# A change to a kernel

A Trainium2 kernel in raw Bass. Each change is traced through the code before it is run; then its result is given, and at the end why.

## The inputs

From the reference program:

~~~python
D_MODEL = 1024
BATCH = 1
SEQ = 512
DEPTH = 1
HEAD_DIM = 64
ATTN_SCALE = HEAD_DIM ** -0.5
SWA_Q_HEADS = 8
SWA_KV_HEADS = 2
SWA_GROUP = SWA_Q_HEADS // SWA_KV_HEADS
SWA_WINDOW = 128
SWA_BLOCK = 128
MOBA_HEADS = 8
MOBA_BLOCK = 256
MOBA_TOPK = 3
MOBA_Q_CHUNK = 32
NUM_BUCKETS = 32
MAX_EXACT = NUM_BUCKETS // 2
MAX_DISTANCE = 2048
N_ATTN_HEADS = SWA_Q_HEADS + MOBA_HEADS
SWA_Q_W = SWA_Q_HEADS * HEAD_DIM
SWA_KV_W = SWA_KV_HEADS * HEAD_DIM
MOBA_W = MOBA_HEADS * HEAD_DIM
N_BRANCHES = 2
IN_WIDTHS = (SWA_Q_W, SWA_KV_W, SWA_KV_W, MOBA_W, MOBA_W, MOBA_W, D_MODEL, D_MODEL)
IN_TOTAL = SWA_Q_W + 2 * SWA_KV_W + 3 * MOBA_W + N_BRANCHES * D_MODEL
D_FF = 4 * D_MODEL
N_MOD = 6
RMS_EPS = 1e-6
DEPTH_2 = 2
N_EVEN = (DEPTH_2 + 1) // 2
N_ODD = DEPTH_2 // 2
MIX_W = D_MODEL
A_WIDTH = MIX_W // 2
A_GROUPS = 8
A_GDIM = A_WIDTH // A_GROUPS
CHUNK = 128
B_WIDTH = MIX_W // 2
B_HEADS = 8
B_HDIM = B_WIDTH // B_HEADS
QBLOCK = 128
C_HEADS = 4
C_V = MIX_W // C_HEADS
def setup_inputs(seed=0):
    out = dict(first_inputs(seed))
    for name, value in second_inputs(seed + 1).items():
        if name != "x":
            out[name + "_2"] = value
    return out
def setup_inputs(seed=0):
    import zlib
    import numpy as np
    out = dict(_drawn_inputs(seed))
    spreads = {}
    factors = {'norm1_g': 7.591,
     'norm2_g': 2.879,
     'attn_sinks': 64.0,
     'sg_ln_g_2': 4.029,
     'sg_ln_b_2': 8.0,
     'sb_q_norm_g_2': 6.675,
     'sb_k_norm_g_2': 6.704,
     'od_conv_b_2': 8.0,
     'od_i_b_2': 64.0,
     'od_out_norm_g_2': 3.662}
    for name, (base, spread) in spreads.items():
        noise = np.random.default_rng([zlib.crc32(name.encode()), seed]).standard_normal(out[name].shape)
        drawn = base * np.exp(spread * noise) if base else spread * noise
        out[name] = jnp.asarray(drawn.astype(out[name].dtype))
    for name, factor in factors.items():
        out[name] = (out[name] * factor).astype(out[name].dtype)
    return out
~~~

## The kernel

This version passes the check below. Parts that the changes do not touch are left out, as marked.

~~~python
from contextlib import ExitStack
import numpy as np
import concourse.bass as bass
from concourse import mybir
P = 128
S = 512
KT = 8
F32 = mybir.dt.float32
F32R = mybir.dt.float32r
ALU = mybir.AluOpType
ACT = mybir.ActivationFunctionType
AX = mybir.AxisListType.X
NEG = -1.0e30
# ... lines 14 to 17 left out
COLS = {}
_at = 0
for _name, _n in (("ada_b", 48), ("norm1", 8), ("norm2", 8), ("final", 8), ("mix0", 8), ("mix1", 8),
                  ("mlp0", 8), ("mlp1", 8), ("sinks", 8), ("qn", 1), ("kn", 1), ("convw", 32), ("convb", 8),
                  ("ong", 8), ("ib", 1), ("fb", 1)):
    COLS[_name] = (_at, _at + _n)
    _at += _n
NPAR = _at
CC = {"ident": (0, 128), "ones": (128, 256), "bd": (256, 384), "U": (384, 512), "tri": (512, 640),
# ... lines 27 to 34 stand in the diff
        plan += [f, ("ada", 16 + 2 * n), ("ada", 17 + 2 * n)]
    plan += [("gb", n) for n in range(8)]
    plan += [("br", n) for n in range(8)] + [("wo", n) for n in range(8)]
    def mlp(tag):
# ... lines 39 to 53 left out
def build(nc, W, X, CV, PAR, CON, OH, LNG, LNB, SGB, SGW, RB, OUT):
    scr = nc.dram_tensor("bias_scratch", (16, 640), F32)
    plan = chunk_plan()
    engines = ("sync", "scalar", "vector", "gpsimd", "tensor")
    queue = {e: [] for e in engines}
    count, waited, sems = {}, {}, {}
    with ExitStack() as ctx:
        def sb(name, shape, dt=F32):
            return ctx.enter_context(nc.sbuf_tensor(name, shape, dt))
        def put(eng, fn, waits, sem, by=1):
            for t in waits:
                if t is not None and waited.get((eng, t[0]), 0) < t[1]:
                    waited[(eng, t[0])] = t[1]
                    queue[eng].append(("w", t))
            if sem is None:
                queue[eng].append(("i", fn, None, 0))
                return None
            if sem not in sems:
                sems[sem] = ctx.enter_context(nc.semaphore(sem))
            count[sem] = count.get(sem, 0) + by
            queue[eng].append(("i", fn, sem, by))
            return (sem, count[sem])
        def pe(fn, waits=(), sem=None):
            return put("tensor", fn, waits, sem)
        def act(fn, waits=(), sem="act"):
            return put("scalar", fn, waits, sem)
        def dve(fn, waits=(), sem="dve"):
            return put("vector", fn, waits, sem)
        def pool(fn, waits=(), sem="pool"):
            return put("gpsimd", fn, waits, sem)
        def dma(fn, sem, waits=(), eng="sync"):
            return put(eng, fn, waits, sem, 16)
# ... lines 86 to 89 left out
        XT = sb("XT", [P, KT, S])
        par = sb("par", [P, NPAR])
        con = sb("con", [P, NCON])
        mod = sb("mod", [P, 48])
        gs = sb("gs", [P, 24])
        TMP = sb("TMP", [P, 4, S])
        CSB = sb("CSB", [P, 1024])
        SQ = sb("SQ", [P, S])
# ... lines 98 to 100 left out
        bank_free = [()] * 8
        def ps(b, lo=0, hi=S):
            return PSB[b][:, lo:hi]
        def pc(name, j=0):
            return par[:, COLS[name][0] + j:COLS[name][0] + j + 1]
# ... lines 106 to 110 left out
            def take(self, *shape):
                n = 1
                for d in shape:
                    n *= d
                v = ARENA[:, self.at:self.at + n]
                self.at += n
                assert self.at <= ARENA_N, self.at
                if len(shape) == 2:
                    v = v.rearrange("p (a b) -> p a b", b=shape[1])
                if len(shape) == 3:
                    v = v.rearrange("p (a b c) -> p a b c", b=shape[1], c=shape[2])
                return v
        def r32(ap):
            return ap.bitcast(F32)
        nchunk = len(plan)
        split_ids = [i for i, (k, _) in enumerate(plan) if k != "ada"]
        split_no = {i: n for n, i in enumerate(split_ids)}
        raw_free = [None] * NRAW
        raw_tok = [None] * nchunk
# ... lines 130 to 136 stand in the diff
                state["dma"] += 1
                r = i % NRAW
                raw_tok[i] = dma(lambda e, i=i, r=r: e.dma_start(RAW[:, r, :], W[i]), f"raw{r}", [raw_free[r]])
        def release(i, tok):
# ... lines 141 to 157 left out
        def take(key):
            i = state["next"]
            assert plan[i] == key, (plan[i], key)
            state["next"] += 1
            while key[0] != "ada" and state["split"] <= split_no[i]:
# ... lines 163 to 169 stand in the diff
        WIDE, NARROW = (0, 1, 4, 5), (0, 1)
        ring = {"n": 0, "banks": WIDE}
        def gbank():
            b = ring["banks"][ring["n"] % len(ring["banks"])]
# ... lines 174 to 179 stand in the diff
                run.append((i, split_no[i] % NHL, gbank(), rhs, evac))
            end = []
            for k in range(KT):
                if k == 5 and mid is not None:
                    mid()
                for i, s, b, rhs, _ in run:
                    hi, lo, tok = rhs(k)
                    wh, wl = WH[:, s, 128 * k:128 * k + 128], WL[:, s, 128 * k:128 * k + 128]
                    pe(lambda e, b=b, wh=wh, hi=hi, k=k: e.matmul(ps(b), wh, hi, start=(k == 0), stop=False),
                       [hl_tok[i], tok, *(bank_free[b] if k == 0 else ())])
                    pe(lambda e, b=b, wh=wh, lo=lo: e.matmul(ps(b), wh, lo, start=False, stop=False))
                    t = pe(lambda e, b=b, wl=wl, hi=hi, k=k: e.matmul(ps(b), wl, hi, start=False, stop=(k == KT - 1)),
                           (), "mm" if k == KT - 1 else None)
                    if k == KT - 1:
                        hl_free[s] = t
                        end.append(t)
            if end_ is not None:
                split_ahead()
                end_()
            for (_, _, b, _, evac), t in zip(run, end):
                bank_free[b] = evac(b, t)
            split_ahead()
        def vgemm(tag, c0, rhs, banks, evac):
            def part(c):
# ... lines 204 to 209 stand in the diff
                for tt in range(4):
                    b = banks[tt]
                    for kk in range(2):
                        k = 2 * c + kk
                        hi, lo, tok = rhs(k)
                        h1, l1 = hi[:, 128 * tt:128 * tt + 128], lo[:, 128 * tt:128 * tt + 128]
                        wh, wl = WH[:, s, 512 * kk:512 * kk + 512], WL[:, s, 512 * kk:512 * kk + 512]
                        pe(lambda e, b=b, k=k, h1=h1, wh=wh: e.matmul(ps(b), h1, wh, start=(k == 0), stop=False),
                           [hl_tok[i], tok, *(bank_free[b] if k == 0 else ())])
                        pe(lambda e, b=b, h1=h1, wl=wl: e.matmul(ps(b), h1, wl, start=False, stop=False))
                        last = k == KT - 1
                        t = pe(lambda e, b=b, l1=l1, wh=wh, last=last: e.matmul(ps(b), l1, wh, start=False, stop=last),
                               (), "mm" if (tt == 3 and kk == 1) or last else None)
                    done.append(t)
                hl_free[s] = t
                if c == 3:
                    for tt in range(4):
                        bank_free[banks[tt]] = evac(tt, banks[tt], done[tt])
                split_ahead()
            return [lambda c=c: part(c) for c in range(4)]
        def ada(j):
            i = take(("ada", j))
            r = i % NRAW
            c0 = COLS["ada_b"][0] + j
# ... lines 234 to 238 left out
        tmp_free = [()] * 4
# ... lines 240 to 245 left out
        ident = cc("ident")
        sq_state = {"t": None, "free": None}
        def square_in(k, tok):
# ... lines 249 to 253 left out
            tq = act(lambda e: e.activation(TMP[:, j, :], XT[:, k, :], ACT.Square), [tok, *tmp_free[j]], "sq")
            sq_state["t"] = dve(lambda e: e.tensor_tensor(SQ[:], SQ[:], TMP[:, j, :], ALU.add), [tq, sq_state["t"]], "ssq")
            tmp_free[j] = (sq_state["t"],)
        def token_sums(tiles, b, c0):
            for tt in range(4):
                for n, (ap, tok) in enumerate(tiles):
                    t = pe(lambda e, tt=tt, ap=ap, n=n: e.matmul(PSB[b][:, c0 + tt:c0 + tt + 1],
                                                                 ap[:, 128 * tt:128 * tt + 128], ones1,
                                                                 start=(n == 0), stop=(n == len(tiles) - 1)),
                           [tok, t_con, *bank_free[b]], "ss" if tt == 3 and n == len(tiles) - 1 else None)
            return t
# ... lines 265 to 286 left out
        def fold(k, tok, g, dst, waits):
            hi, lo = dst[0][:, k, :], dst[1][:, k, :]
            t2 = act(lambda e: e.activation(hi, XT[:, k, :], ACT.Identity, scale=g(k)), [tok, *waits], "n_hi")
# ... lines 290 to 292 left out
        def folded(out, g, dst, waits, then):
            def f(k, tok):
                out[k] = fold(k, tok, g, dst, waits())
                then(k, tok)
            return f
        def norm_x(trs, g, shift, dst, gtok, after):
            out = []
            for k in range(KT):
                j = tmp()
                t1 = dve(lambda e, j=j, k=k: e.scalar_tensor_tensor(TMP[:, j, :], XT[:, k, :], g(k), ps(7),
# ... lines 303 to 313 left out
        def split_psum(dst, k, after):
            def f(b, t):
                hi, lo = dst[0][:, k, :], dst[1][:, k, :]
                t2 = act(lambda e: e.activation(hi, ps(b), ACT.Copy), [t, after], "o_hi")
                t3 = dve(lambda e: e.tensor_tensor(lo, ps(b), r32(hi), ALU.subtract), [t2], "o_lo")
# ... lines 319 to 333 left out
        def mlp(tag, rhs, dst, gcol, xtok, t_read, then, scaled):
            for blk in range(4):
                hid = [None] * KT
                jobs = []
                for n in range(8):
                    def ev(b, t, n=n):
                        j = tmp()
                        hi, lo = dst[0][:, n, :], dst[1][:, n, :]
                        if scaled:
                            t1 = dve(lambda e: e.scalar_tensor_tensor(TMP[:, j, :], ps(b), 0.0, SQ[:], ALU.max, ALU.mult),
                                     [t, RS["t"], *tmp_free[j]], "rr")
                            t2 = act(lambda e: e.activation(TMP[:, j, :], TMP[:, j, :], ACT.Square), [t1], "sqr")
                        else:
                            t1 = act(lambda e: e.activation(TMP[:, j, :], ps(b), ACT.Relu), [t, *tmp_free[j]], "relu")
                            t2 = dve(lambda e: e.tensor_tensor(TMP[:, j, :], TMP[:, j, :], TMP[:, j, :], ALU.mult),
                                     [t1], "sqr")
                        t3 = act(lambda e: e.activation(hi, TMP[:, j, :], ACT.Copy), [t2, t_read], "h_hi")
# ... lines 351 to 357 left out
                for job in jobs[2 if blk == 0 else 0:]:
                    gemm(job)
                mlp_in["t"] = ("mm", count["mm"])
                for n in range(8):
                    gemm(((tag + "o", 8 * blk + n), lambda k: hid[k],
                          add_x(n, gcol, xtok, then if blk == 3 else None)))
                t_read = ("mm", count["mm"])
            return t_read
        t_csb = dma(lambda e: e.dma_start(CSB[:], bass.AP(CV.tensor, CV.offset, [[0, P], [1, 1024]])), "d_c",
# ... lines 367 to 373 stand in the diff
        ohm = ar.take(640)
        rbt = ar.take(16)
        vbias = ar.take(640)
        t_oh = dma(lambda e: e.dma_start(oh[0:32, :], OH[0:32]), "d_oh", eng="scalar")
        t_oh = dma(lambda e: e.dma_start(ohm[0:16, :], OH[32:48]), "d_oh", eng="scalar")
# ... lines 379 to 388 stand in the diff
            ada(8 + k)
# ... lines 390 to 396 stand in the diff
        bank_free[6] = (t,)
        t = act(lambda e: e.activation(nrs, nrs, ACT.Sqrt), [t], "sqrt")
        t = dve(lambda e: e.reciprocal(nrs, nrs), [t], "rs")
# ... lines 400 to 417 stand in the diff
        def h1(k):
            return h1t[k]
        for n, (lo, hi) in enumerate(((0, 512), (512, 640))):
            t = pe(lambda e, lo=lo, hi=hi, n=n: e.matmul(PSB[2 + n][0:16, 0:hi - lo], rbt[0:32, :], oh[0:32, lo:hi],
                                                         start=True, stop=True), [t_oh], "vb")
            t_v = dve(lambda e, lo=lo, hi=hi, n=n: e.tensor_tensor(vbias[0:16, lo:hi], PSB[2 + n][0:16, 0:hi - lo],
                                                                   ohm[0:16, lo:hi], ALU.add), [t, t_oh], "vb_sb")
            bank_free[2 + n] = (t_v,)
        t_scr = dma(lambda e: e.dma_start(scr.ap(), vbias[0:16, :]), "d_scr", [t_v], eng="gpsimd")
        ar = Arena()
        QA = ar.take(4, S)
# ... lines 429 to 434 left out
        ER = ar.take(3, 1280)
        PT = ar.take(2, 1280)
# ... lines 437 to 442 left out
        tq = {}
        def keep(name, n, dst):
            def f(b, t):
                r = act(lambda e: e.activation(dst, ps(b), ACT.Copy), [t, t_arena, t_xs_end], "ev")
# ... lines 447 to 454 stand in the diff
            tq["va"] = act(lambda e: e.activation(TMP[:, j_va, :], ps(b), ACT.Copy), [t, *tmp_free[j_va]], "ev")
            return (tq["va"],)
        gemm((("va", 0), h1, ev_va))
        t_vb = [None] * 4
        def ev_vb(tt, b, t):
            t_vb[tt] = act(lambda e: e.activation(VB[:, tt, :], ps(b), ACT.Copy), [t, t_arena], "ev")
            return (t_vb[tt],)
        for part in vgemm("vb", 0, h1, [2, 3, 4, 5], ev_vb):
# ... lines 463 to 466 left out
        tmp_free[j_va] = (t,)
        t_va = act(lambda e: e.activation(VA.rearrange("p a b -> p (a b)"), ps(6), ACT.Copy), [t, t_arena], "ev")
        bank_free[6] = (t_va,)
# ... lines 470 to 476 left out
        pt_free = [()] * 2
        sm_free = [()] * 3
        hs = {}
# ... lines 480 to 485 left out
        def softmax_block(q, z, i, psap, width, t_T, t_mm, off, init, t_init):
            E = ER[:, z, off:off + width]
# ... lines 488 to 490 left out
            t2 = act(lambda e: e.activation(E, E, ACT.Exp, bias=mn, scale=-1.0, accum_out=sm[:, z, 8 + i:9 + i]),
                     [t1], "exp")
            return t1, t2
        def swa_a(h, q, z):
            c, r0 = h % 4, 64 * (h // 4)
            t_T = load_bias(h, q, 256)
            for i in range(4):
# ... lines 498 to 505 left out
                if i % 2:
                    for ii in (i - 1, i):
                        w2 = 128 if ii == 0 else 256
                        t1, t2 = softmax_block(q, z, ii, ps(b, 256 * (ii % 2), 256 * (ii % 2) + w2), w2, t_T, t,
# ... lines 510 to 513 left out
        def swa_n(h, q, z):
# ... lines 515 to 520 left out
            for i in range(4):
                w = 128 if i == 0 else 256
                E = ER[:, z, 256 * i:256 * i + w]
# ... lines 524 to 527 left out
        def swa_b(h, q, z):
            t_p = []
            for half in range(2):
                b = 4 + half
                for i in (2 * half, 2 * half + 1):
                    for jj in range(1 if i == 0 else 2):
                        c0 = 256 * (i % 2) + 128 * jj
                        src = ER[:, z, 256 * i + 128 * jj:256 * i + 128 * jj + 128]
                        last = i % 2 == 1 and jj == 1
# ... lines 537 to 539 left out
                    act(lambda e, b=b: e.activation(PT[:, q, 0:128], ps(b, 0, 128), ACT.Copy), [t, *pt_free[q]], "ptA")
                    r = act(lambda e, b=b: e.activation(PT[:, q, 256:512], ps(b, 256, 512), ACT.Copy), (), "ptA")
                else:
                    r = dve(lambda e, b=b: e.tensor_copy(PT[:, q, 512:1024], ps(b)), [t, *pt_free[q]], "ptD")
# ... lines 544 to 565 left out
        MOFF = [0, 128, 384, 768]
        OFF = [0, 512, 896, 1152]
        WID = [512, 384, 256, 128]
        def mb_a(h, q, z):
# ... lines 570 to 573 left out
            for i, (b, c0) in enumerate([(2, 0), (2, 128), (3, 0), (7, 0)]):
# ... lines 575 to 580 left out
                for ii in ([] if i == 0 else [0, 1] if i == 1 else [i]):
                    w2 = 128 * (ii + 1)
                    c2 = [0, 128, 0, 0][ii]
                    t1, t2 = softmax_block(q, z, ii, ps(b, c2, c2 + w2), w2, t_T, t, MOFF[ii], 3.0e38, None)
                    bank_free[b] = (t1,)
            tr_free[q] = (t1,)
            hs[("m", h)] = t2
        def mb_n(h, q, z):
            t = dve(lambda e: e.reciprocal(sm[:, z, 20:24], sm[:, z, 8:12]), [hs[("m", h)]], "dn")
            for i in range(4):
                E = ER[:, z, MOFF[i]:MOFF[i] + 128 * (i + 1)]
                t3 = dve(lambda e, i=i, E=E: e.tensor_scalar(E, E, sm[:, z, 20 + i:21 + i], None, ALU.mult),
# ... lines 593 to 617 stand in the diff
            for jb in range(4):
                t = pe(lambda e, jb=jb: e.matmul(PSB[b][r0:r0 + 64, 128 * jb:512], VB[:, jb, 64 * h:64 * h + 64],
                                                 PT[:, q, OFF[jb]:OFF[jb] + WID[jb]],
                                                 start=(jb == 0), stop=(jb == 3)),
                       [*hs[("m", h)], *t_vb, *(bank_free[b] if jb == 0 else ())], "pv" if jb == 3 else None)
            pt_free[q] = (t,)
# ... lines 624 to 643 left out
        side = [f_gemm(("qb", n), h1, keep("qb", n, QB[:, n, :])) for n in range(4)]
        side += [f_gemm(("kb", n), h1, keep("kb", n, KB[:, n, :])) for n in range(4)]
        side += [f_gemm(("ga", n), h1, keep_ga(n)) for n in range(8)]
        for n, f in enumerate(side):
            fill += [f, f_ada(16 + 2 * n)]
        steps = [("s", h) for h in (0, 4, 1, 5, 2, 6, 3, 7)] + [("m", h) for h in range(8)]
        stage_a = {"s": swa_a, "m": mb_a}
        stage_n = {"s": swa_n, "m": mb_n}
# ... lines 652 to 657 stand in the diff
        for n in range(len(steps) + 2):
            if n >= 2:
                stage(stage_b, n - 2)
            if 1 <= n <= len(steps):
# ... lines 662 to 667 stand in the diff
                b, t = stage(stage_c, n - 2)
                if kind == "s" and h >= 4:
                    close(B, att, b, t, h - 4, None)
                if kind == "m" and h % 2 == 1:
# ... lines 672 to 677 stand in the diff
        ar = Arena()
        GB = ar.take(8, S)
        for n in range(8):
            gemm((("gb", n), h1, ev_gate(GB[:, n, :], t_gb, n, [t_qk_end])))
            t_ga[n] = act(lambda e, n=n: e.activation(XT[:, n, :], XT[:, n, :], ACT.Sigmoid), [t_ga[n]], "sg")
        t_h1_end = ("mm", count["mm"])
        mrg = [None] * KT
        xtok = [None] * KT
        for n in range(8):
# ... lines 687 to 706 left out
            t1 = dve(lambda e, n=n, j=j, b=bb[0]: e.tensor_tensor(TMP[:, j, :], ps(b), XT[:, n, :], ALU.mult),
# ... lines 708 to 710 left out
            t2 = dve(lambda e, n=n, j2=j2, b=bb[1]: e.tensor_tensor(TMP[:, j2, :], ps(b), GB[:, n, :], ALU.mult),
                     [t, t_gb[n], *tmp_free[j2]], "mrg")
            bank_free[bb[1]] = (t2,)
            t3 = dve(lambda e, j=j, j2=j2: e.tensor_tensor(TMP[:, j, :], TMP[:, j, :], TMP[:, j2, :], ALU.add),
# ... lines 715 to 773 left out
        ar = Arena()
# ... lines 775 to 777 left out
        MX = ar.take(4, S)
# ... lines 779 to 788 left out
        t_old = [("mrg", count["mrg"]), t_pv_end, t_qk_end]
        def bcast(ap, n):
            return bass.AP(ap.tensor, ap.offset, [ap.ap[0], [0, n], ap.ap[1]])
        tq = {}
# ... lines 793 to 891 left out
        bank_free[6] = (xtok[7],)
# ... lines 893 to 898 left out
        def spatial():
            for gp in range(4):
                b = gbank()
                for tt in range(4):
                    for g in (2 * gp, 2 * gp + 1):
                        r0 = 64 * (g % 2)
                        last = tt == 3 and g % 2 == 1
# ... lines 906 to 914 left out
        def ev_u(n):
            def f(b, t):
# ... lines 917 to 919 left out
                t2 = dve(lambda e: e.tensor_tensor(TMP[:, j, :], TMP[:, j, :], MX[:, n, :], ALU.mult),
                         [t1, t_mx[n]], "um")
                hi, lo = A[0][:, n, :], A[1][:, n, :]
                t3 = act(lambda e: e.activation(hi, TMP[:, j, :], ACT.Copy), [t2, t_mlp_end], "n_hi")
                t4 = dve(lambda e: e.tensor_tensor(lo, TMP[:, j, :], r32(hi), ALU.subtract), [t3], "n_lo")
                tmp_free[j] = (t4,)
                y[n] = (hi, lo, t4)
                return (t0,)
            return f
        spatial()
# ... lines 930 to 935 stand in the diff
        PIECES = [(0, 512), (512, 1024), (1024, 1280)]
        z_free = [(), (), (t_spg, *t_mx)]
        st_ring = {"n": 0}
# ... lines 939 to 946 left out
        def st_a(h, q, z):
            c, r0 = h // 2, 64 * (h % 2)
            Z, L = ZR[z], SP[:, q, :]
# ... lines 950 to 966 left out
        def st_b(h, q, z):
            Z, L = ZR[z], SP[:, q, :]
            U, ON = cc("U"), cc("ones")
# ... lines 970 to 973 left out
            for part, (lo, hi) in zip(parts, PIECES):
# ... lines 975 to 980 left out
                td = dve(lambda e, b=b, lo=lo, hi=hi: e.tensor_tensor(Z[:, lo:hi], Z[:, lo:hi], ps(b, 0, hi - lo),
                                                                      ALU.subtract), [t], "zd")
                if lo == 0:
                    ts = diag_select(Z, td, NEG)
# ... lines 985 to 998 left out
        for n in range(10):
# ... lines 1000 to 1004 left out
            if n >= 2:
                b, t = st_c(n - 2, n % 2, (n - 2) % 3)
                if n % 2 == 1:
# ... lines 1008 to 1020 stand in the diff
        def h5(k):
            return h5t[k]
        ar = Arena()
# ... lines 1024 to 1033 stand in the diff
        cs8 = ar.take(2, 32)
        at0 = ar.at
        CT = ar.take(2, 516)
        ar.at = at0
        WR = ar.take(2, 1280)
        t = pool(lambda e: e.memset(CT[:, 0, 0:3], 0.0), t_old, "pad")
        t_pad = pool(lambda e: e.memset(CT[:, 1, 0:3], 0.0), (), "pad")
        li, fx, t2r = LI[0:4, :], FX[0:4, :], T2[0:4, :]
        def ev_gates(b, t):
            t1 = dve(lambda e: e.tensor_tensor(li, PSB[b][0:4, :], SQ[0:4, :], ALU.mult), [t, RS["t"], *t_old], "rr")
# ... lines 1044 to 1047 left out
        def gates():
# ... lines 1049 to 1056 left out
            t = dve(lambda e: e.tensor_tensor(t2r, t2r, fx, ALU.add), [t], "gt")
            one = cc("ones")[0:4, :]
            ones512 = bass.AP(one.tensor, one.offset, [one.ap[0], [0, S]])
            t = dve(lambda e: e.tensor_tensor_scan(fx, ones512, t2r, 0.0, ALU.mult, ALU.subtract), [t, t_con], "gt")
            t = dve(lambda e: e.tensor_tensor(li, li, fx, ALU.subtract), [t], "gt")
            t = dve(lambda e: e.tensor_tensor_scan(t2r, li, li, 0.0, ALU.max, ALU.max), [t], "gt")
            t = dve(lambda e: e.scalar_tensor_tensor(fx, fx, -1.0, t2r, ALU.mult, ALU.subtract), [t], "gt")
# ... lines 1064 to 1069 stand in the diff
                j = tmp()
                tc = dve(lambda e: e.tensor_tensor(CT[:, q, 3:515], ps(b), SQ[:], ALU.mult),
# ... lines 1072 to 1090 stand in the diff
                r = act(lambda e, n=RS["n"]: e.activation(VO[:, tt, 512 * half:512 * half + 512], ps(b), ACT.Identity,
                                                          scale=n[:, tt:tt + 1]), [t, RS["tn"], *t_old], "ev")
                t_vo[half][tt] = r
# ... lines 1094 to 1100 stand in the diff
        def og(n):
            def f(b, t):
                o = OG[:, n % 4, :]
                t = dve(lambda e: e.tensor_tensor(o, ps(b), SQ[:], ALU.mult), [t, RS["t"], *og_free[n % 4], *t_old], "rr")
                t_og[n] = act(lambda e: e.activation(o, o, ACT.Sigmoid), [t], "sg")
                return (t,)
# ... lines 1107 to 1145 stand in the diff
            W = WR[:, q, :]
            sq_t = []
            for e_, b in ((0, 5), (1, 7)):
                for i in range(4):
                    l = VO[:, i, 256 * h + 128 * e_:256 * h + 128 * e_ + 128]
                    t = pe(lambda e, b=b, i=i, l=l: e.matmul(
                        ps(b, 128 * i, 512), l, W[:, OFF[i]:OFF[i] + WID[i]], start=(i == 0), stop=(i == 3)),
                        [ts, *t_vo[0], *(t_vo[1] if h >= 2 else ()), *(bank_free[b] if i == 0 else ())],
                        "nd" if i == 3 else None)
                j = tmp()
                tc = act(lambda e, e_=e_, b=b: e.activation(HT[:, e_, :], ps(b), ACT.Copy), [t, *ht_free["t"]], "num")
                tq_ = act(lambda e, j=j, b=b: e.activation(TMP[:, j, :], ps(b), ACT.Square), [*tmp_free[j]], "sq")
                bank_free[b] = (tq_,)
                sq_t.append((j, tq_, tc))
            for tt in range(4):
                for i in range(tt + 1):
                    w = W[:, OFF[i] + 128 * (tt - i):OFF[i] + 128 * (tt - i) + 128]
                    t = pe(lambda e, tt=tt, i=i, w=w: e.matmul(PSB[6][:, tt:tt + 1], w, ones1, start=(i == 0),
# ... lines 1164 to 1169 stand in the diff
            c = cs8[:, q, :]
            em = emc.rearrange("p (a b) -> p a b", b=4)[:, :, h]
            t = dve(lambda e: e.tensor_copy(c[:, 0:8], PSB[6][:, 0:8]), [t, *cs_free[q]], "hd")
            bank_free[6] = (t,)
            t = dve(lambda e: e.scalar_tensor_tensor(c[:, 8:12], c[:, 0:4], -1.0, c[:, 0:4], ALU.mult, ALU.max), [t], "hd")
            t = dve(lambda e: e.tensor_tensor(c[:, 8:12], c[:, 8:12], em, ALU.max), [t, t_em], "hd")
            t = dve(lambda e: e.reciprocal(c[:, 12:16], c[:, 8:12]), [t], "hd")
            t = dve(lambda e: e.tensor_tensor(c[:, 16:20], c[:, 4:8], c[:, 12:16], ALU.mult), [t], "hd")
            t = dve(lambda e: e.tensor_tensor(c[:, 16:20], c[:, 16:20], c[:, 12:16], ALU.mult), [t], "hd")
            t = dve(lambda e: e.tensor_scalar(c[:, 16:20], c[:, 16:20], 1.0 / 256, EPS, ALU.mult, ALU.add), [t], "hd")
            t = act(lambda e: e.activation(c[:, 16:20], c[:, 16:20], ACT.Sqrt), [t], "sqrt")
            t = dve(lambda e: e.reciprocal(c[:, 16:20], c[:, 16:20]), [t], "hd")
            t = dve(lambda e: e.tensor_tensor(c[:, 20:24], c[:, 16:20], c[:, 12:16], ALU.mult), [t], "hd")
            hs[("f", h)] = (t, sq_t[0][2], sq_t[1][2])
        ht_free = {"t": ()}
        def ml_c(h, q):
            t, *t_num = hs[("f", h)]
            tf = spread(cs8[:, q, 20:24], t, 4)
            cs_free[q] = (tf,)
            for e_ in range(2):
                k = 2 * h + e_
                j = tmp()
                t1 = dve(lambda e, k=k, e_=e_, j=j: e.scalar_tensor_tensor(
                    TMP[:, j, :], HT[:, e_, :], pc("ong", k), ps(4), ALU.mult, ALU.mult),
                    [tf, t_num[e_], *tmp_free[j]], "hn")
                t2 = dve(lambda e, k=k, j=j: e.tensor_tensor(TMP[:, j, :], TMP[:, j, :], OG[:, k % 4, :], ALU.mult),
                         [t1, t_og[k]], "hn")
                og_free[k % 4] = (t2,)
                hi, lo = A[0][:, k, :], A[1][:, k, :]
                t3 = act(lambda e, j=j, hi=hi: e.activation(hi, TMP[:, j, :], ACT.Copy), [t2, t_mlp_end], "n_hi")
                t4 = dve(lambda e, j=j, hi=hi, lo=lo: e.tensor_tensor(lo, TMP[:, j, :], r32(hi), ALU.subtract),
                         [t3], "n_lo")
                tmp_free[j] = (t4,)
                y[k] = (hi, lo, t4)
            bank_free[4] = (t1,)
            ht_free["t"] = (t1,)
# ... lines 1206 to 1213 stand in the diff
                t = pe(lambda e, i=i, b=b, c0=c0, src=src: e.transpose(
                    PSB[b][:, c0 + 4 * i:c0 + 4 * i + 4], src[0:4, 128 * i:128 * i + 128], con[0:4, 0:4]),
                    [hs["rows"], t_con, *bank_free[b]], "tr" if i == 3 and c0 else None)
# ... lines 1217 to 1252 stand in the diff
        put("sync", None, [("d_out", count["d_out"])], None)
        block = ctx.enter_context(nc.Block())
        def program(name):
            def body(eng):
                for item in queue[name]:
                    if item[0] == "w":
                        eng.wait_ge(sems[item[1][0]], item[1][1])
# ... lines 1260 to 1269 left out
def constants():
    con = np.zeros((P, NCON), np.float32)
# ... lines 1272 to 1291 left out
def kernel(**inputs):
# ... lines 1293 to 1299 left out
    win, ada = v["w_in"][0], v["ada_w"][0]
# ... lines 1301 to 1314 left out
    plan = chunk_plan()
    W = np.empty((len(plan), 128, 1024), np.float32)
# ... lines 1317 to 1345 left out
    con, oh = constants()
# ... lines 1347 to 1364 left out
~~~

## The check

Each version is built for the chip and then run in the instruction-level simulator with its race detector on. The run must end, and the outputs must be finite and agree with the reference within bounds. A version can fail by a data race, a semaphore race, a deadlock, NaN or inf, wrong values, a read of memory that it has not written, or a refusal by the build. The simulator fills memory that was never written with NaN and refuses most reads of bytes that still belong to an earlier tile.

## Change 1, to the kernel above

~~~diff
--- before.py
+++ after.py
@@ -27,8 +27,8 @@
       "cmask": (640, 768), "sel": (768, 1280)}
 NCON = 1280
 def chunk_plan():
-    plan = [("qa", 0), ("qa", 1), ("qa", 2)] + [("ada", j + d) for j in range(8) for d in (8, 0)]
-    plan += [("qa", 3), ("ka", 0), ("va", 0)]
+    plan = [("qa", 0), ("qa", 1)] + [("ada", j + d) for j in range(8) for d in (8, 0)]
+    plan += [("qa", 2), ("qa", 3), ("ka", 0), ("va", 0)]
     plan += [("vb", c) for c in range(4)]
     for n, f in enumerate([("qb", n) for n in range(4)] + [("kb", n) for n in range(4)]
                           + [("ga", n) for n in range(8)]):
@@ -130,7 +130,7 @@
         released = [False] * nchunk
         hl_free = [None] * NHL
         hl_tok = [None] * nchunk
-        state = {"dma": 0, "split": 0, "next": 0}
+        state = {"dma": 0, "split": 0, "next": 0, "late": False}
         def load_ahead():
             while state["dma"] < nchunk and (state["dma"] < NRAW or released[state["dma"] - NRAW]):
                 i = state["dma"]
@@ -163,7 +163,9 @@
                 assert split_ids[state["split"]] < state["dma"]
                 split_next()
             return i
-        def split_ahead():
+        def split_ahead(late=False):
+            if state["late"] != late:
+                return
             done = sum(1 for i in split_ids if i < state["next"])
             while state["split"] < min(done + NHL, len(split_ids)) and split_ids[state["split"]] < state["dma"]:
                 split_next()
@@ -174,6 +176,7 @@
             ring["n"] += 1
             return b
         def gemm(*jobs, mid=None, end_=None):
+            split_ahead(True)
             run = []
             for key, rhs, evac in jobs:
                 i = key if isinstance(key, int) else take(key)
@@ -204,6 +207,7 @@
                 nonlocal banks
                 if banks is None:
                     banks = [gbank() for _ in range(4)]
+                split_ahead(True)
                 i = take((tag, c0 + c))
                 s = split_no[i] % NHL
                 done = []
@@ -367,7 +371,8 @@
                     eng="scalar")
         load_ahead()
         t_par = dma(lambda e: e.dma_start(par[:], PAR), "d_par", eng="scalar")
-        t_x = dma(lambda e: e.dma_start(XT[:].rearrange("p k s -> p (k s)"), X), "d_x", eng="scalar")
+        t_x0 = [dma(lambda e, k=k: e.dma_start(XT[:, k:k + 2, :].rearrange("p k s -> p (k s)"), X[:, S * k:S * k + 2 * S]),
+                    f"d_in{k}", eng="scalar") for k in range(0, KT, 2)]
         t_con = dma(lambda e: e.dma_start(con[:], CON), "d_con", eng="scalar")
         ar = Arena()
         oh = ar.take(640)
@@ -379,10 +384,9 @@
         t_oh = dma(lambda e: e.dma_start(rbt[0:32, :], RB), "d_oh", eng="scalar")
         t_cs = act(lambda e: e.activation(CSB[:], CSB[:], ACT.Silu), [t_csb], "cs")
         A, B = RA
-        qa_at = [take(("qa", n)) for n in range(3)]
+        qa_at = [take(("qa", n)) for n in range(2)]
         xs, xn = (ARENA[:, o:o + 4096].rearrange("p (a b) -> p a b", b=S) for o in (2560, 9216))
-        sq = [act(lambda e, k=k: e.activation(xs[:, k, :], XT[:, k, :], ACT.Square), [t_x], "sq") for k in range(KT)]
-        t = t_xs_end = token_sums([(xs[:, k, :], sq[k]) for k in range(KT)], 6, 0)
+        sq = [act(lambda e, k=k: e.activation(xs[:, k, :], XT[:, k, :], ACT.Square), [t_x0[k // 2]], "sq") for k in range(KT)]
         n1 = COLS["norm1"][0]
         t_m, h1t = [None] * KT, [None] * KT
         def scale_shift(k):
@@ -390,7 +394,12 @@
             t = ada(k)
             t_m[k] = dve(lambda e: e.scalar_tensor_tensor(gs[:, 8 + k:9 + k], mod[:, 8 + k:9 + k], 1.0,
                                                           par[:, n1 + k:n1 + k + 1], ALU.add, ALU.mult), [t], "g1")
-        scale_shift(0)
+        t = sq[0]
+        for k in range(1, KT):
+            t = dve(lambda e, k=k: e.tensor_tensor(xs[:, 0, :], xs[:, 0, :], xs[:, k, :], ALU.add), [t, sq[k]], "ssq")
+            if k == 3:
+                scale_shift(0)
+        t = t_xs_end = token_sums([(xs[:, 0, :], t)], 6, 0)
         scale_shift(1)
         nrs = NS[:, 7, 0:4]
         t = dve(lambda e: e.tensor_scalar(nrs, PSB[6][:, 0:4], 1.0 / 1024, EPS, ALU.mult, ALU.add), [t], "rs")
@@ -400,18 +409,24 @@
         t = spread(nrs, t, 7)
         t_r = act(lambda e: e.activation(SQ[:], ps(7), ACT.Copy), [t], "rb")
         bank_free[7] = (t_r,)
+        los = []
+        def low(k, j, hi, lo, t):
+            t = pool(lambda e: e.tensor_tensor(lo, TMP[:, j, :], r32(hi), ALU.subtract), [t], "h1_lo")
+            tmp_free[j] = (t,)
+            h1t[k] = (hi, lo, t)
         for k in range(KT):
             if 1 <= k < KT - 1:
                 scale_shift(k + 1)
-            tn = pool(lambda e, k=k: e.tensor_tensor(xn[:, k, :], XT[:, k, :], SQ[:], ALU.mult), [t_r, t_x], "xn")
+            tn = pool(lambda e, k=k: e.tensor_tensor(xn[:, k, :], XT[:, k, :], SQ[:], ALU.mult), [t_r, t_x0[k // 2]], "xn")
             j = tmp()
             hi, lo = A[0][:, k, :], A[1][:, k, :]
             t1 = act(lambda e, k=k, j=j: e.activation(TMP[:, j, :], xn[:, k, :], ACT.Identity, scale=gs[:, 8 + k:9 + k],
                                                       bias=mod[:, k:k + 1]), [tn, t_m[k], *tmp_free[j]], "nrm")
             t2 = act(lambda e, j=j, hi=hi: e.activation(hi, TMP[:, j, :], ACT.Copy), [t1], "n_hi")
-            t3 = dve(lambda e, j=j, hi=hi, lo=lo: e.tensor_tensor(lo, TMP[:, j, :], r32(hi), ALU.subtract), [t2], "n_lo")
-            tmp_free[j] = (t3,)
-            h1t[k] = (hi, lo, t3)
+            los.append((k, j, hi, lo, t2))
+            if k:
+                low(*los.pop(0))
+        low(*los.pop(0))
         t_xn_end = t1
         t_xread = tn
         sq_state["free"] = tn
@@ -447,8 +462,9 @@
                 tq[(name, n)] = r
                 return (r,)
             return f
-        gemm(*((qa_at[n], h1, keep("qa", n, QA[:, n, :])) for n in range(3)))
-        gemm((("qa", 3), h1, keep("qa", 3, QA[:, 3, :])))
+        gemm(*((qa_at[n], h1, keep("qa", n, QA[:, n, :])) for n in range(2)))
+        for n in (2, 3):
+            gemm((("qa", n), h1, keep("qa", n, QA[:, n, :])))
         gemm((("ka", 0), h1, keep("ka", 0, KA[:, 0, :])))
         j_va = tmp()
         def ev_va(b, t):
@@ -593,25 +609,26 @@
                          [t], "pn")
             sm_free[z] = (t3,)
             hs[("m", h)] = t3
+        def turn(h, q, z, b, group, eng):
+            pieces = [(i, jb) for jb in group for i in range(jb, 4)]
+            for m, (i, jb) in enumerate(pieces):
+                src = ER[:, z, MOFF[i] + 128 * jb:MOFF[i] + 128 * jb + 128]
+                t = pe(lambda e, m=m, src=src: e.transpose(ps(b, 128 * m, 128 * m + 128), src, ident),
+                       [hs[("m", h)], t_con, *bank_free[b]], "tr" if m == len(pieces) - 1 else None)
+            w = 128 * len(pieces)
+            dst = PT[:, q, OFF[group[0]]:OFF[group[0]] + w]
+            if eng is dve:
+                r = dve(lambda e: e.tensor_copy(dst, ps(b, 0, w)), [t, *pt_free[q]], "ptD")
+            else:
+                r = act(lambda e: e.activation(dst, ps(b, 0, w), ACT.Copy), [t, *pt_free[q]], "ptA")
+            bank_free[b] = (r,)
+            return t, r
         def mb_b(h, q, z):
-            tps = []
-            for n, (grp, b) in enumerate((((0,), 4), ((1,), 5), ((2, 3), 4))):
-                pieces = [(i, jb) for jb in grp for i in range(jb, 4)]
-                for m, (i, jb) in enumerate(pieces):
-                    src = ER[:, z, MOFF[i] + 128 * jb:MOFF[i] + 128 * jb + 128]
-                    t = pe(lambda e, m=m, src=src, b=b: e.transpose(ps(b, 128 * m, 128 * m + 128), src, ident),
-                           [hs[("m", h)], t_con, *bank_free[b]], "tr" if m == len(pieces) - 1 else None)
-                w = 128 * len(pieces)
-                dst = PT[:, q, OFF[grp[0]]:OFF[grp[0]] + w]
-                if n == 1:
-                    r = dve(lambda e, dst=dst, b=b, w=w: e.tensor_copy(dst, ps(b, 0, w)), [t, *pt_free[q]], "ptD")
-                else:
-                    r = act(lambda e, dst=dst, b=b, w=w: e.activation(dst, ps(b, 0, w), ACT.Copy),
-                            [t, *pt_free[q]], "ptA")
-                bank_free[b] = (r,)
-                tps.append(r)
+            hs[("p", h)] = [turn(h, q, z, 4, (0,), act)[1], turn(h, q, z, 5, (1,), dve)[1]]
+        def mb_b2(h, q, z):
+            t, r = turn(h, q, z, 4, (2, 3), act)
             er_free[z] = (t,)
-            hs[("m", h)] = tps
+            hs[("m", h)] = hs[("p", h)] + [r]
         def mb_c(h, q, z):
             r0 = 64 * (h % 2)
             b = 6
@@ -652,6 +669,7 @@
         stage_b = {"s": swa_b, "m": mb_b}
         stage_c = {"s": swa_c, "m": mb_c}
         ring["banks"] = NARROW
+        state["late"] = True
         def stage(fns, n):
             kind, h = steps[n]
             return fns[kind](h, n % 2, n % 3)
@@ -662,6 +680,8 @@
                 stage(stage_n, n - 1)
             if n < len(steps):
                 stage(stage_a, n)
+            if n >= 2 and steps[n - 2][0] == "m":
+                stage({"m": mb_b2}, n - 2)
             filler(2)
             if n >= 2:
                 kind, h = steps[n - 2]
@@ -672,6 +692,8 @@
                     close(B, att, b, t, 4 + h // 2, None)
         filler(len(fill))
         ring["banks"] = WIDE
+        state["late"] = False
+        split_ahead()
         t_mod = t_ada[-1]
         t_qk_end = ("qk", count["qk"])
         t_pv_end = ("pv", count["pv"])
@@ -930,6 +952,7 @@
         t_spg = ("spg", count["spg"])
         t = head_norm(3)
         ring["banks"] = NARROW
+        state["late"] = True
         fill += vgemm("ev", 0, h3, WIDE, ev_ve) + [f_gemm(("eu", n), h3, ev_u(n)) for n in range(4)]
         fill[0:1] = [fill[0], lambda t=t: head_apply(3, t)]
         LATE = {0: (512, 384), 2: (896, 128), 1: (1024, 256)}
@@ -1008,13 +1031,15 @@
                     close(A, y, b, t, 4 + (n - 2) // 2, t_mlp_end)
         filler(len(fill))
         ring["banks"] = WIDE
+        state["late"] = False
+        split_ahead()
         t_h3_end = ("mm", count["mm"])
         t_old = [("pv", count["pv"]), ("qk", count["qk"]), ("um", count["um"])]
         h4t, h5t, h6t = [None] * KT, [None] * KT, [None] * KT
         ewo = [(("ewo", n), lambda k: y[k],
                 add_x(n, None, xtok, folded(h4t, par_g("mlp0"), B, lambda: (t_par, t_h3_end), square_in))) for n in range(8)]
-        gemm(*ewo[0:3])
-        for n in range(3, 8):
+        gemm(*ewo[0:2])
+        for n in range(2, 8):
             gemm(ewo[n])
         t_mlp_end = mlp("m1", lambda k: h4t[k], A, None, xtok, ("mm", count["mm"]),
                         folded(h5t, par_g("mix1"), B, lambda: (mlp_in["t"],), square_in), True)
@@ -1024,10 +1049,9 @@
         QK = ar.take(8, S)
         VO = ar.take(4, 1024)
         OG = ar.take(4, S)
-        NMB = ar.take(2, S)
+        NMB = ar.take(4, S)
         HT = ar.take(2, S)
-        LI = ar.take(S)
-        FX = ar.take(S)
+        LI, FX = CSB[:, 0:512], CSB[:, 512:1024]
         T2 = ar.take(S)
         acol = ar.take(16)
         emc = ar.take(16)
@@ -1064,6 +1088,7 @@
             hs["rows"] = dve(lambda e: e.tensor_scalar(t2r, t2r, -1.0, None, ALU.mult), [t], "gt")
         tq = {}
         ct_free = [()] * 2
+        conv_at = {}
         def ev_conv(n):
             def f(b, t):
                 q = n // 4
@@ -1072,19 +1097,24 @@
                          [t, t_pad, RS["t"], *ct_free[q], *t_old], "rr")
                 t = act(lambda e: e.activation(TMP[:, j, :], CT[:, q, 3:515], ACT.Identity, scale=pc("convw", 4 * n + 3),
                                                bias=pc("convb", n)), [tc, *tmp_free[j]], "cv0")
-                for d in range(3):
-                    t = dve(lambda e, d=d: e.scalar_tensor_tensor(TMP[:, j, :], CT[:, q, d:d + S], pc("convw", 4 * n + d),
-                                                                  TMP[:, j, :], ALU.mult, ALU.add), [t], "cv")
-                ct_free[q] = (t,)
-                t = act(lambda e: e.activation(QK[:, n, :], TMP[:, j, :], ACT.Silu), [t], "silu")
-                tmp_free[j] = (t,)
-                tq[n] = t
+                conv_at[n] = (j, t)
                 return (tc,)
             return f
+        def conv(n):
+            q = n // 4
+            j, t = conv_at[n]
+            for d in range(3):
+                t = dve(lambda e, d=d: e.scalar_tensor_tensor(TMP[:, j, :], CT[:, q, d:d + S], pc("convw", 4 * n + d),
+                                                              TMP[:, j, :], ALU.mult, ALU.add), [t], "cv")
+            ct_free[q] = (t,)
+            tq[n] = act(lambda e: e.activation(QK[:, n, :], TMP[:, j, :], ACT.Silu), [t], "silu")
+            tmp_free[j] = (tq[n],)
         gemm((("og8", 0), h5, ev_gates), (("oqk", 0), h5, ev_conv(0)), mid=sums, end_=bring)
+        last = 0
         for n in (4, 1, 5, 2, 6, 3, 7):
             gemm((("oqk", n), h5, ev_conv(n)))
-        t_cv_end = ("cv", count["cv"])
+            conv(last)
+            last = n
         t_vo = [[None] * 4, [None] * 4]
         def ev_vo(half):
             def f(tt, b, t):
@@ -1094,7 +1124,8 @@
                 return (r,)
             return f
         w_free = [()] * 2
-        nm_free = [()] * 2
+        t_nm = [None] * 4
+        qk6_free = {"t": bank_free[6]}
         cs_free = [()] * 2
         og_free = [()] * 4
         t_og = [None] * 8
@@ -1107,39 +1138,35 @@
             gemm((("oo", n), h5, f))
         def ml_a(h, q):
             W = WR[:, q, :]
-            sel = con[0:4, CC["sel"][0] + 128 * h:CC["sel"][0] + 128 * h + 128]
-            b = 6
-            t = pe(lambda e, b=b: e.matmul(ps(b), sel, T2[0:4, :], start=True, stop=True),
-                   [hs["rows"], t_con, *bank_free[b]], "bc")
-            t_nm = act(lambda e, b=b: e.activation(NMB[:, q, :], ps(b), ACT.Copy), [t, *nm_free[q]], "nm")
-            bank_free[b] = (t_nm,)
             j = tmp()
             dm = TMP[:, j, :].rearrange("p (a b) -> p a b", a=4)
-            nv = NMB[:, q, :].rearrange("p (a b) -> p a b", a=4)
+            nv = NMB[:, h, :].rearrange("p (a b) -> p a b", a=4)
             t_dm = dve(lambda e: e.tensor_tensor(dm, nv, bcast(cc("cmask"), 4), ALU.add),
-                       [t_nm, t_con, *tmp_free[j]], "dm")
+                       [t_nm[h], t_con, *tmp_free[j]], "dm")
             for i in range(4):
                 ac = acol[:, 4 * i + h:4 * i + h + 1]
                 t_w = act(lambda e, i=i, ac=ac: e.activation(W[:, OFF[i]:OFF[i] + 128], TMP[:, j, 128 * i:128 * i + 128],
                                                              ACT.Exp, bias=ac), [t_dm, t_ac, t_cv_end, *w_free[q]], "wx")
                 if i < 3:
                     t_w = act(lambda e, i=i, ac=ac: e.activation(W[:, OFF[i] + 128:OFF[i] + WID[i]],
-                                                                 NMB[:, q, 128 * (i + 1):512], ACT.Exp, bias=ac), (), "wx")
+                                                                 NMB[:, h, 128 * (i + 1):512], ACT.Exp, bias=ac), (), "wx")
             tmp_free[j] = (t_w,)
-            nm_free[q] = (t_w,)
-            b3 = 4
             for i in range(4):
-                b = (2, 3, b3, b3)[i]
-                c0 = 256 if i == 3 else 0
+                b = (2, 3, 6, 6)[i]
+                c0 = (0, 0, 64, 320)[i]
                 t = pe(lambda e, i=i, b=b, c0=c0: e.matmul(
                     ps(b, c0, c0 + WID[i]), QK[:, 4 + h, 128 * i:128 * i + 128], QK[:, h, 128 * i:512],
-                    start=True, stop=True), [tq[h], tq[4 + h], *(bank_free[b] if i < 3 else ())],
+                    start=True, stop=True), [tq[h], tq[4 + h], *(bank_free[b] if i < 2 else qk6_free["t"])],
                     "qk" if i != 2 else None)
                 if i != 2:
                     lo, hi = ((0, 512), (512, 896), (896, 1280))[min(i, 2)]
-                    ts = dve(lambda e, b=b, lo=lo, hi=hi: e.scalar_tensor_tensor(
-                        W[:, lo:hi], ps(b, 0, hi - lo), 128.0 ** -0.5, W[:, lo:hi], ALU.mult, ALU.mult), [t, t_w], "sw")
-                    bank_free[b] = (ts,)
+                    c0 = 64 if i == 3 else 0
+                    ts = dve(lambda e, b=b, lo=lo, hi=hi, c0=c0: e.scalar_tensor_tensor(
+                        W[:, lo:hi], ps(b, c0, c0 + hi - lo), 128.0 ** -0.5, W[:, lo:hi], ALU.mult, ALU.mult), [t, t_w], "sw")
+                    if i < 2:
+                        bank_free[b] = (ts,)
+                    else:
+                        qk6_free["t"] = (ts,)
             hs[("w", h)] = ts
         def ml_b(h, q):
             ts = hs[("w", h)]
@@ -1164,6 +1191,9 @@
                                                                stop=(i == tt)),
                            [t_con, *(bank_free[6] if tt == 0 else ())], "nd" if tt == 3 and i == 3 else None)
             w_free[q] = (t,)
+            hs[("n", h)] = sq_t
+        def ml_b2(h, q):
+            sq_t = hs[("n", h)]
             t = token_sums([(TMP[:, j, :], tok) for j, tok, _ in sq_t], 6, 4)
             for j, _, _ in sq_t:
                 tmp_free[j] = (t,)
@@ -1206,8 +1236,12 @@
         def vo(half):
             for part in vgemm("ov", 4 * half, h5, None, ev_vo(half)):
                 part()
+        v0 = vgemm("ov", 0, h5, None, ev_vo(0))
+        v0[0]()
+        conv(last)
         gates()
-        vo(0)
+        for part in v0[1:]:
+            part()
         b = gbank()
         for i in range(4):
             for c0, src in ((0, LI), (16, FX)):
@@ -1217,36 +1251,37 @@
         t_ac = dve(lambda e, b=b: e.tensor_copy(acol, PSB[b][:, 0:16]), [t], "ac")
         t_em = act(lambda e, b=b: e.activation(emc, PSB[b][:, 16:32], ACT.Exp), [t, t_ac], "em")
         bank_free[b] = (t_ac, t_em)
+        for h in range(4):
+            b = gbank()
+            t = pe(lambda e, b=b, h=h: e.matmul(ps(b), con[0:4, CC["sel"][0] + 128 * h:CC["sel"][0] + 128 * h + 128],
+                                                T2[0:4, :], start=True, stop=True), [hs["rows"], t_con, *bank_free[b]], "bc")
+            t_nm[h] = act(lambda e, b=b, h=h: e.activation(NMB[:, h, :], ps(b), ACT.Copy), [t, *t_old], "nm")
+            bank_free[b] = (t_nm[h],)
+        t_cv_end = ("cv", count["cv"])
         ml_a(0, 0)
-        vo(1)
+        for part in vgemm("ov", 4, h5, None, ev_vo(1)):
+            part()
         ml_a(1, 1)
         ring["banks"] = NARROW
-        og(0)
-        ml_b(0, 0)
-        og(1)
-        ml_c(0, 0)
-        ml_a(2, 0)
-        og(2)
-        ml_b(1, 1)
-        og(3)
-        ml_c(1, 1)
-        ml_a(3, 1)
-        og(4)
-        ml_b(2, 0)
-        og(5)
-        ml_c(2, 0)
-        ml_b(3, 1)
-        og(6)
-        og(7)
-        ml_c(3, 1)
+        state["late"] = True
+        for h in range(4):
+            ml_b(h, h % 2)
+            og(2 * h)
+            ml_b2(h, h % 2)
+            og(2 * h + 1)
+            ml_c(h, h % 2)
+            if h < 2:
+                ml_a(h + 2, h % 2)
+        state["late"] = False
         ring["banks"] = WIDE
+        split_ahead()
         t_h5_end = ("mm", count["mm"])
         def store_x(k, tok):
             dma(lambda e: e.dma_start(OUT[:, S * k:S * k + S], XT[:, k, :]), "d_out", [tok])
         owo = [(("owo", n), lambda k: y[k], add_x(n, None, xtok, folded(h6t, par_g("mlp1"), B, lambda: (t_h5_end,), square_in)))
                for n in range(8)]
-        gemm(*owo[0:3])
-        for n in range(3, 8):
+        gemm(*owo[0:2])
+        for n in range(2, 8):
             gemm(owo[n])
         mlp("m2", lambda k: h6t[k], A, None, xtok, ("mm", count["mm"]), store_x, True)
         assert state["next"] == nchunk
~~~

### Trace

1. Hunks in order.
- Plan: ("qa", 2) moves behind the ada chunks.
- `state["late"]` and `split_ahead(late)`: weight splits move to the start of gemm/vgemm parts in late mode.
- X load becomes four DMAs on `d_in0/2/4/6`.
- The squares are summed on DVE into `xs[:, 0, :]` ("ssq"), then one `token_sums` runs into bank 6.
- `lo` of h1 moves to pool ("h1_lo"), deferred one trip.
- The qa gemms are regrouped 2+1+1.
- `mb_b` splits into `turn` and `mb_b2` (banks 4, 5, 4).
- Late mode is switched on around three loops; ewo/owo groups go 3 to 2.
- NMB grows to 4 slots; LI and FX alias CSB.
- `conv` is deferred from `ev_conv`.
- `ml_a`: the NMB matmul is hoisted out, and pieces 2 and 3 move from bank 4 to bank 6 (columns 64 to 447) under `qk6_free`.
- `ml_b2` is split off; the final schedule is a loop over h.

2. Plan against `take`. `qa_at` takes qa0 and qa1. `scale_shift(k)` calls `ada(8 + k)` then `ada(k)`, for k = 0 (inside the ssq loop), 1, then 2 to 7. After that come qa2 and qa3. This matches the new plan, so the assert holds.

3. X load. Each `d_in{k}` has one DMA, and readers wait for 16 through `t_x0[k // 2]`. The slices are `X[:, S*k : S*k+2S]` for k = 0, 2, 4, 6 and cover 4096 columns. The ssq chain waits on the previous add and on `sq[k]`, and `token_sums` waits on the last add. `t_xs_end` therefore follows all reads of xs.

4. Pool `low`. The operands TMP, `r32(hi)` and `lo` are all SBUF, so pool can reach them. `lo` is a matmul operand whose partner is read through `r32`, so its type is probably float32r; the allocation is left out and legality on pool cannot be settled. With four TMP slots, `tmp_free[j]` for trip k is set at trip k+1, before trip k+4 reuses the slot. The body of `tmp()` is left out. `low` waits on t2, which covers both inputs.

5. `turn` and `mb_b2`. For step n-2 the first turn uses bank 4 and sets `bank_free[4] = (r,)`. `mb_b2` waits on that token before its transposes. In between run `stage_n(n-1)` and `stage_a(n)`; `mb_a` uses banks 2, 3 and 7 and writes `hs[("m", h)]` for a different head. `er_free[z]` is now set after `stage_a(n)`, but `stage_a(n)` uses z = n % 3, not (n-2) % 3. The next user of that z is step n+1, one trip later, so the token is in place by then.

6. Deferred conv. The order is 0, 4, 1, 5, 2, 6, 3, 7, so q alternates 0, 1. The sequence is ev(0), ev(4), conv(0), ev(1), conv(4), and so on. ev(1) writes `CT[:, 0]` after conv(0) has set `ct_free[0]`. The TMP slot of ev(7) is held across `v0[0]()`, which has c = 0 and no evacuation; conv(7) then frees it. `t_cv_end` is read after conv(7), so the W writes over CT wait for it. LI and FX over CSB depend on the last reader of CSB, in lines left out.

7. Bank 6 in the new schedule. The accessors are:
- PE writes in `ml_a`, columns 64 to 319 and 320 to 447, waiting on `qk6_free["t"]`.
- The DVE read `ts` of `ps(6, 64, 448)`, which sets only `qk6_free["t"] = (ts,)`; `bank_free[6]` is untouched.
- PE writes in `ml_b` to `PSB[6][:, tt:tt + 1]`, waiting on `[t_con, *(bank_free[6] if tt == 0 else ())]`.
- PE writes in `token_sums` to columns 4 to 7, waiting on `bank_free[6]`.
- The DVE copy of `PSB[6][:, 0:8]`, which sets `bank_free[6]`.

All of these span 128 partitions. The Trainium skill, "PSUM — Partial Sum Buffer", states that two engines in one bank and quadrant at once collide even on disjoint columns, so guarding must be by bank and not by address.

8. First trips. Each `ml_a` increments "sw" three times (i = 0, 1, 3). Counting from the value before `ml_a(0, 0)`, head 0 ends at +3 and head 1 at +6. The DVE read of bank 6 for head 1 is the "sw" +6 instruction.
- `ml_b(0, 0)` follows. Its value matmuls wait on `hs[("w", 0)]`, which is "sw" +3.
- They also wait on `bank_free[5]` and `bank_free[7]`. Those tokens were set earlier, by `vgemm("ov", 4, ...)` evacuations or older code, all issued before `ml_a(1, 1)`.
- The eight value matmuls run, then the denominator matmuls write `PSB[6][:, 0:4]`. They wait on `bank_free[6]`, a token older than any `ml_a`.

Does anything order these PE writes after the read "sw" +6? No PE instruction between the bank-6 matmuls of `ml_a(1, 1)` and these writes waits on "sw" +6. The first such wait is in `ml_b(1, 1)` or `ml_a(2, 0)`. The `split_ahead` calls are not in this stretch, since `og(0)` comes later. The DVE read itself waits on "qk" and on `t_w`, the Exp chain on ACT, so it can still be pending. The PE write to bank 6 columns 0 to 3 and the DVE read of columns 64 to 447 are unordered: a bank conflict. Before the change these pieces sat in bank 4, with `bank_free[4] = (ts,)` recorded.

9. Middle and last trips.
- `ml_a(2, 0)` follows `ml_c(0, 0)`. Its bank-6 writes wait on "sw" +6 only. The DVE copy of columns 0 to 7 in `ml_b2(0)` heads the "hd" chain, and `spread(cs8..., t, 4)` consumes its end. If `spread` waits on PE, as its bank argument suggests, that pair is ordered; its body is left out.
- `ml_b(1, 1)` waits on "sw" +6, while the read of bank 6 for head 2 is "sw" +9. Its denominator writes are again unordered with that read.
- `ml_b(2, 0)` repeats this against +12.
- `ml_b(3, 1)` waits on +12 and is clean.

The written-bits do no harm: each `start=True` clears bits only, and no accumulation group is open when another begins on the in-order PE stream.

10. Remaining places.
- HT in `ml_b(h)` waits on `ht_free`, set by `ml_c(h-1)` earlier in program order.
- `og(2h)` waits on `og_free[k % 4]`, set two heads before.
- The TMP slots in `sq_t` are held across `og(2h)`, whose evacuation takes no TMP.
- `W` slot q in `ml_a(h + 2)` waits on `w_free[q]` from `ml_b(h)`.
- NMB writes wait on `t_old`, and readers wait on `t_nm[h]`.
- The arena is unchanged: NMB gains 1024 words, and LI and FX give back 1024.
- Late mode: `take` still forces a split when one is needed. The wait inside `split_next` is left out.

11. Weighing. A build refusal of the pool write in step 4 would come first, but nothing printed shows it. The fault that the printed lines do show is in step 8: the `PSB[6][:, tt:tt + 1]` writes of `ml_b(0, 0)` against the DVE read of `ps(6, 64, 448)` from `ml_a(1, 1)`. The missing order holds on every schedule and recurs for heads 1 and 2. The columns are disjoint, so detection depends on the bank-level rule, which the check counts among races. The forecast is a data race as a PSUM bank conflict in bank 6.

Verdict before the run: it fails with a data race (chance of passing: 22 in 100).

### Result

The version failed with a data race.

~~~text
PsumBankConflict: PSUM bank conflict (core 0): DVE READ(ps6) and the earlier PE WRITE(ps6) both use PSUM bank 6, partitions 0-31, and nothing orders them: the earlier instruction is PE instruction #6042 and engine DVE is only synchronized with PE instructions through #6026.
Prior Instruction I-12760 :  PE Matmult out=[dt.float32@ps6_set+3:[[512, 128], [1, 1]]] in=[dt.float32@con_set+128:[[1280, 128], [1, 1]], dt.float32@ARENA_set+14688:[[17056, 128], [1, 128]]] start_tensor_calc=False stop_tensor_calc=False tile_size=(128, 128) tile_position=(0, 0) 
Current Instruction I-5123 : DVE TensorScalarPtr wait:S[qk]>=70 out=[dt.float32@ARENA_set+16096:[[17056, 128], [1, 384]]] in=[dt.float32@ps6_set+64:[[512, 128], [1, 384]], 0.08838834764831845, dt.float32@ARENA_set+16096:[[17056, 128], [1, 384]]] op0=AluOpType.mult reverse0=False op1=AluOpType.mult reverse1=False apply_transpose=False is_tensor_scalar_addr=False is_scalar_tensor_tensor=True is_tensor_tensor_scan=False negate_second_output=False  update:S[sw]++1
~~~

## Trying a fix

Step 8 found it. PE #6042 writes column 3 of bank 6 from `W` slot 0 in `ml_b`; the DVE read of `ps6_set+64`, 384 wide, belongs to slot 1's `ml_a`. Repair: one token list, `bank_free[6]`, for every bank-6 access, which also covers step 9's pairs.

~~~diff
--- before.py
+++ after.py
@@ -1126,5 +1126,4 @@
         w_free = [()] * 2
         t_nm = [None] * 4
-        qk6_free = {"t": bank_free[6]}
         cs_free = [()] * 2
         og_free = [()] * 4
@@ -1157,5 +1156,5 @@
                 t = pe(lambda e, i=i, b=b, c0=c0: e.matmul(
                     ps(b, c0, c0 + WID[i]), QK[:, 4 + h, 128 * i:128 * i + 128], QK[:, h, 128 * i:512],
-                    start=True, stop=True), [tq[h], tq[4 + h], *(bank_free[b] if i < 2 else qk6_free["t"])],
+                    start=True, stop=True), [tq[h], tq[4 + h], *bank_free[b]],
                     "qk" if i != 2 else None)
                 if i != 2:
@@ -1164,8 +1163,5 @@
                     ts = dve(lambda e, b=b, lo=lo, hi=hi, c0=c0: e.scalar_tensor_tensor(
                         W[:, lo:hi], ps(b, c0, c0 + hi - lo), 128.0 ** -0.5, W[:, lo:hi], ALU.mult, ALU.mult), [t, t_w], "sw")
-                    if i < 2:
-                        bank_free[b] = (ts,)
-                    else:
-                        qk6_free["t"] = (ts,)
+                    bank_free[b] = (ts,)
             hs[("w", h)] = ts
         def ml_b(h, q):
~~~

`ml_b` now waits for the "sw" read of the latest `ml_a` before its denominator writes, and the next `ml_a` waits for the "hd" copy before it writes bank 6. Every awaited instruction is issued earlier and needs nothing from the waiting one, so no cycle arises. Pieces 2 and 3 still share one wait, since the token changes only after piece 3. The remaining risk is a second fault later in the run, in left-out lines or the final layer. Chance of passing: 86 in 100.

The patched version passed the check.

The run confirms that the check no longer meets the conflict; the patched version was not run on a chip. The patch cures the fault: each denominator group now waits for the latest score read of bank 6. It gives up the separate waiting that `qk6_free` allowed, while pieces 2 and 3 stay in bank 6. The wait of `ml_a` on the copy in `ml_b2` was not tested alone, so its need is not proven.

## Why change 1 failed

The deciding rule comes from the Trainium skill, "PSUM — Partial Sum Buffer": two engines in one bank and quadrant collide even on disjoint columns. By that page, overlapping accesses on a chip raise a collision error and mostly give the reader wrong data (not run).

Before the change these pieces sat in bank 4, and `bank_free[b] = (ts,)` recorded their read where the next writers of that bank looked for it.

The trace in hindsight. The forecast was right. Step 8 decided it: it followed the "sw" counts +3 and +6 and found no PE wait on the second before the denominator writes; step 7 supplied the bank rule. The message does not name the head, so step 8's pair is likely. Step 9's repeats are the same fault, removed by the same lines. The doubts over left-out lines (pool write of `lo` in step 4, CSB alias in step 6, `split_next` in step 10) are settled for the check alone: the patched version keeps that code and passes. The doubt over `spread` in step 9 is not settled, because the patch also makes the bank-6 matmuls of `ml_a(2, 0)` wait on `bank_free[6]`, the token of the DVE copy in `ml_b2`. Step 8's claim about the `bank_free[5]` and `bank_free[7]` tokens rested partly on unprinted code.

To carry over. When a change moves matmul outputs into unused columns of a PSUM bank that other code also writes, check that any two accesses to one bank and quadrant by different engines are ordered, whatever columns they touch. One token per bank is a simple way to do it. A separate token for a column range orders only the accesses that wait on it and what is ordered behind those waits; the others need an order from elsewhere.
